# A change to a kernel

A Trainium2 kernel in raw Bass. Each change is traced through the code before it is run; then its result is given, and at the end why.

## The inputs

From the reference program:

~~~python
D_MODEL = 1024
BATCH = 1
SEQ = 512
DEPTH = 2
HEAD_DIM = 64
N_EVEN = (DEPTH + 1) // 2
N_ODD = DEPTH // 2
NORM_EPS = 1e-6
D_FF = ((8 * D_MODEL // 3 + 255) // 256) * 256
POOL_WINDOWS = (2, 4, 8, 16)
POOL_GROUPS = len(POOL_WINDOWS)
POOL_WIDTH = D_MODEL // 4
POOL_GC = POOL_WIDTH // POOL_GROUPS
ATTN_Q_HEADS = (3 * D_MODEL // 4) // HEAD_DIM
ATTN_KV_HEADS = ATTN_Q_HEADS // 3
GQA_GROUP = ATTN_Q_HEADS // ATTN_KV_HEADS
WINDOW = 128
ATTN_BLOCK = 128
ROPE_THETA = 10000.0
EVEN_IN = POOL_WIDTH + (ATTN_Q_HEADS + 2 * ATTN_KV_HEADS) * HEAD_DIM
EVEN_MIX = POOL_WIDTH + ATTN_Q_HEADS * HEAD_DIM
CONV_CH = D_MODEL // 2
CONV_K = 31
SSM_INNER = D_MODEL
SSM_HEAD_DIM = 64
SSM_HEADS = SSM_INNER // SSM_HEAD_DIM
SSM_GROUPS = 4
SSM_STATE = 128
SSM_CONV = 4
SSM_CHUNK = 128
SSM_XBC = SSM_INNER + 2 * SSM_GROUPS * SSM_STATE
ODD_IN = 2 * CONV_CH + SSM_INNER + SSM_XBC + 2 * SSM_HEADS
ODD_MIX = CONV_CH + SSM_INNER
GRID_W = 64
Q_BLOCK = 128
EPS = 1e-6
def setup_inputs(seed=0):
    out = dict(first_inputs(seed))
    for name, value in second_inputs(seed + 1).items():
        if name != "x":
            out[name + "_2"] = value
    return out
def setup_inputs(seed=0):
    import zlib
    import numpy as np
    out = dict(_drawn_inputs(seed))
    spreads = {}
    factors = {'ev_sink': 8.0,
     'cv_ln_b': 4.383,
     'ssm_conv_b': 2.782,
     'q_norm_g_2': 7.412,
     'k_norm_g_2': 7.501,
     'q_a_norm_g_2': 5.779}
    for name, (base, spread) in spreads.items():
        noise = np.random.default_rng([zlib.crc32(name.encode()), seed]).standard_normal(out[name].shape)
        drawn = base * np.exp(spread * noise) if base else spread * noise
        out[name] = jnp.asarray(drawn.astype(out[name].dtype))
    for name, factor in factors.items():
        out[name] = (out[name] * factor).astype(out[name].dtype)
    return out
~~~

## The kernel

This version passes the check below. Parts that the changes do not touch are left out, as marked.

~~~python
from collections import namedtuple
from contextlib import ExitStack
import concourse.bass as bass
import numpy as np
from concourse import mybir
P = 128
S = 512
D = 1024
KD = D // P
F = 2816
NF = F // P
EPS = 1e-6
# ... lines 13 to 25 left out
ACCS = 5
STAT, SPREAD = 5, 6
TURNED, HEADS = 5, (4, 7)
BEHIND = 3
# ... lines 30 to 62 left out
SH, SG, SN = 16, 4, 128
# ... lines 64 to 68 left out
RAWS = 5
# ... lines 70 to 74 left out
class Counts:
    def __init__(self):
        self.blocks = 0
        self.tiles = 0
# ... lines 79 to 84 left out
        self.units = 0
        self.heads = 0
# ... lines 87 to 91 left out
    def copy(self):
        k = Counts()
        k.blocks, k.tiles, k.hidden, k.sums, k.squares = self.blocks, self.tiles, self.hidden, self.sums, self.squares
        k.norms, k.xr, k.xn, k.units, k.heads = self.norms, self.xr, self.xn, self.units, self.heads
# ... lines 96 to 126 left out
def build(nc, t, stop=99):
    with ExitStack() as ctx:
# ... lines 129 to 148 left out
        red = sb("red", [P, 4, 12])
# ... lines 150 to 164 left out
        e_tab, e_wg, e_small, e_nsink, e_mask, e_ident, _, e_pw, e_u, e_a, e_qk, e_v, m_hi, m_lo = over(
# ... lines 166 to 175 left out
        o_tab, o_small, o_a, o_r, o_dt, o_nr, o_mask, identb, o_r3, o_part, o_pick, _, o_x, o_b, o_c, o_xt, o_z, o_g, o_cv = over(
            "hh", *odd_fixed, ("o_xt", [P, 4, D], F32), ("o_z", [P, KD, S], F32), ("o_g", [P, CONV_T, S], F32),
            ("o_cv", [P, CONV_T, S], F32))
        y_lo, _, z_hi, g_hi = over("hh", *[(n + "_", s, d) for n, s, d in odd_fixed[:-2]], ("y_lo", [P, 2, SG, S], F32R),
# ... lines 180 to 187 left out
        b_tab, b_small, c_hi, c_lo, b_qk, b_va, b_rot, _, b_qn, b_qr, b_kn, b_kr, b_vb = over(
# ... lines 189 to 193 left out
        qk_lo, _, qn_lo, _, kn_lo = over("hh", *[(n + "_l", s, d) for n, s, d in tab2 + head2], ("qk_lo", [P, RAWS, S], F32R),
                                         ("qk_gap", [P, 3 * S], F32), ("qn_lo", [P, 4, S], F32R), ("qr_gap", [P, 2 * S], F32),
                                         ("kn_lo", [P, 4, S], F32R))[4:]
        (ya_hi, ya_lo, b_turned, yb_hi, yb_lo, mm_hi, mm_lo) = over(
            "hh", *[(n + "_", s, d) for n, s, d in tab2], ("ya_hi", [P, 4, S], F32R), ("ya_lo", [P, 4, S], F32R),
# ... lines 199 to 203 left out
        extra_raw = over("hh", *[(n + "_", s, d) for n, s, d in hidden], ("extra_raw", [P, 7, 1024], F32))[-1]
# ... lines 205 to 212 left out
        bank = [ctx.enter_context(nc.psum_tensor(f"bank{i}", [P, S], F32)) for i in range(8)]
# ... lines 214 to 217 left out
        blocks_done, acc_drained = sem("blocks_done"), sem("acc_drained")
# ... lines 219 to 241 left out
        attended, head_rounded, head_split = sem("attended"), sem("head_rounded"), sem("head_split")
# ... lines 243 to 264 left out
        widths, done, lo_slot, hi_slot, nth_load, lo_before, hi_before, pooled_up_to, not_before, parts_of = ([] for _ in range(10))
# ... lines 266 to 271 left out
        def drained(n):
            return ACCS + n + 1
# ... lines 274 to 320 left out
        def rest_block(pool, g):
            name, b, sums, _ = parts_of[g] or (None, 0, 0, 0)
# ... lines 323 to 332 left out
        def idle_pe(pe, to, n):
            for _ in range(n):
# ... lines 335 to 418 left out
        def grow_dve(dve, ch, e, gain, y, low):
# ... lines 420 to 432 left out
            for i in range(2 * KD):
# ... lines 434 to 439 left out
                if i == 5:
                    post_rstd_dve(dve, e, 1)
                    dve.wait_ge(acc_drained, drained(e.tiles - 1))
# ... lines 443 to 621 left out
        def y_act(act, c, m, y):
            act.wait_ge(sum_used, c.sums + m + 1)
            act.wait_ge(acc_drained, drained(c.tiles + m))
            act.activation(sq[:, m % 2, :], y[:, m, :], ACT.Square).then_inc(y_squared, 1)
        def load_sqrt(act):
            act.activation(red[:, 0, 11:12], meancol[:, 0:1], ACT.Sqrt)
# ... lines 628 to 688 left out
        def turn_dve(dve, e, gain, late, low):
            late(2)
            for i in range(2 * KD):
# ... lines 692 to 698 left out
                if i == 3:
                    late(4)
# ... lines 701 to 741 left out
        def read_wait(q, prod, g):
            if prod in (3, 4) or (prod, g) == (2, 1):
                return acc_drained, drained(q.out + out_tile(q.final, prod, g))
# ... lines 745 to 839 left out
        def mlp_act(act, c, e, kind):
            hn = c.hidden
            def root(q, n):
                for j in range(q.wide * n, q.wide * (n + 1)):
                    round_ahead(act, q.block(j))
                act.wait_ge(acc_drained, drained(q.acc(q.wide * n)))
# ... lines 846 to 898 left out
        def mlp_dve(dve, c, kind):
# ... lines 900 to 945 left out
            def drain_up(q, n):
                if kind == "ffn":
# ... lines 948 to 956 left out
                    dve.wait_ge(acc_drained, drained(q.acc(2 * n + 1)))
# ... lines 958 to 1048 left out
        def attend_pe(pe, c, units, turned, fill, early, ready, freed=()):
            n = len(units)
            for s in range(n + BEHIND + 1):
# ... lines 1052 to 1078 left out
                if 0 <= s - BEHIND < n:
                    u, g = units[s - BEHIND], c.units + s - BEHIND
# ... lines 1081 to 1100 left out
                if 0 <= s - BEHIND - 1 < n:
                    u, g = units[s - BEHIND - 1], c.units + s - BEHIND - 1
                    pe.wait_ge(copied_a, g + 1)
                    pe.wait_ge(copied_b, g + 1)
                    hd = c.heads + u["head"]
                    if u["n"] == 0 and hd >= 2:
                        pe.wait_ge(head_split, hd - 1)
                    if s - BEHIND - 1 in ready:
                        pe.wait_ge(*ready[s - BEHIND - 1])
                    many = u["keys"] // P
                    for j in range(many):
                        for side in range(2):
                            mm = pe.matmul(bank[HEADS[hd % 2]][side * HD:(side + 1) * HD, u["n"] * P:(u["n"] + 1) * P],
# ... lines 1114 to 1116 left out
        def attend_dve(dve, ch, c, units, turned, early=()):
            n = len(units)
            for s in range(n + BEHIND + 3):
                if s in early:
                    early[s]()
                if s < n:
                    u, g = units[s], c.units + s
                    r = red[:, g % 4, :]
# ... lines 1125 to 1137 left out
                if 0 <= s - 1 < n:
                    u, g = units[s - 1], c.units + s - 1
                    r = red[:, g % 4, :]
# ... lines 1141 to 1144 left out
                if 0 <= s - BEHIND < n:
                    u, g = units[s - BEHIND], c.units + s - BEHIND
# ... lines 1147 to 1150 left out
                e = s - BEHIND - 2
                if 0 <= e < n and units[e]["n"] == 3:
                    u, hd = units[e], c.heads + units[e]["head"]
                    dve.wait_ge(head_rounded, hd + 1)
                    dve.tensor_tensor(u["lo"], bank[HEADS[hd % 2]][:], u["hi"].bitcast(F32), ALU.subtract)\
                       .then_inc(head_split, 1)
        def attend_act(act, c, units, turned, extra=()):
            n = len(units)
            for s in range(n + BEHIND + 2):
                if 0 <= s - BEHIND < n:
                    u, g = units[s - BEHIND], c.units + s - BEHIND
# ... lines 1162 to 1166 left out
                if s < n:
                    u, g = units[s], c.units + s
                    r = red[:, g % 4, :]
# ... lines 1170 to 1182 left out
                e = s - BEHIND - 1
                if 0 <= e < n and units[e]["n"] == 3:
                    u, g, hd = units[e], c.units + e, c.heads + units[e]["head"]
                    act.wait_ge(attended, g + 1)
                    act.activation(u["hi"], bank[HEADS[hd % 2]][:], ACT.Copy).then_inc(head_rounded, 1)
        def attend_pool(pool, c, units, extra=()):
            for s, u in enumerate(units):
# ... lines 1190 to 1194 left out
                pool.tensor_tensor(p, p, red[:, g % 4, 8:10].unsqueeze(2).broadcast_to([P, 2, u["keys"]]), ALU.mult)\
                    .then_inc(probs_scaled, 1)
        def attend_end(c, units):
            c.units += len(units)
            c.heads += len(units) // 4
# ... lines 1200 to 1246 left out
        def even_pe(pe, c, e):
# ... lines 1248 to 1260 left out
            def turn_value(i):
                pe.wait_ge(acc_drained, drained(c.tiles + EVEN_TILES.index(("val", i))))
                for m in range(4):
                    mm = pe.transpose(bank[HEADS[i]][:, m * P:(m + 1) * P], e_vt[:, i, m * P:(m + 1) * P], ident[:])
                mm.then_inc(side_done, 1)
            def second_value():
                turn_value(0)
                products(pe, bank[HEADS[1]][:], take_block(pe, k), *xs_of(xh, xl, KD), True, True)
            pe.wait_ge(acc_drained, drained(val_tile))
# ... lines 1270 to 1280 left out
            def pooled_part():
                pe.wait_ge(head_split, c.heads + len(units) // 4 - 1)
                pe.wait_ge(w_rest, rest_done(B + OPEN - 1))
                columns_of((0,))
            attend_pe(pe, c, units, even_turned, {len(units) + BEHIND - 1: pooled_part, len(units) + BEHIND: lambda: columns_of((1,))},
                      {2: second_value, 3: lambda: turn_value(1)},
                      {0: (acc_drained, drained(val_tile + 1)), 4: (acc_drained, drained(val_tile + 3))})
            pe.wait_ge(head_split, c.heads + len(units) // 4 - 1)
            columns_of(range(2, KD - 1))
            pe.wait_ge(head_split, c.heads + len(units) // 4)
# ... lines 1291 to 1319 left out
        def even_dve(dve, ch, c):
# ... lines 1321 to 1325 left out
            def pools(i):
                dve.wait_ge(acc_drained, drained(c.tiles + 1))
# ... lines 1328 to 1342 left out
            def drain_value(i):
                dve.wait_ge(blocks_done, block_done(c.blocks + 10 + i))
                src = bank[HEADS[1] if i else (c.tiles + EVEN_TILES.index(("val", 0))) % ACCS][:]
                dve.tensor_tensor(e_vt[:, i, :], src, factor, ALU.mult).then_inc(acc_drained, 1)
            def copy_value(i):
                dve.wait_ge(side_done, c.at("side") + 3 + i)
                dve.tensor_copy(e_v[:, i, :], bank[HEADS[i]][:]).then_inc(acc_drained, 1)
# ... lines 1350 to 1391 left out
        GLUS = [n for n in range(2 * CONV_T + 1) if n != STEPS_AT]
# ... lines 1393 to 1415 left out
        def odd_pool(pool, c):
# ... lines 1417 to 1448 left out
            pool.wait_ge(acc_drained, drained(c.tiles + len(ORDER_ODD) - 1))
# ... lines 1450 to 1491 left out
        def odd_pe(pe, c, e):
# ... lines 1493 to 1520 left out
            pe.wait_ge(acc_drained, drained(T - 2))
# ... lines 1522 to 1534 left out
            def scan(p, half):
                head, st = units[2 * p]
                out, wide = bank[outs[head // 2 % 2]], S - st * P
                if half == 0:
# ... lines 1539 to 1541 left out
                    if p == 1:
                        pe.wait_ge(acc_drained, drained(T - 1))
# ... lines 1544 to 1552 left out
            for s in range(n + LAG):
# ... lines 1554 to 1557 left out
                u, late = divmod(s + 1, 4)
                if late == 0 and u < n // 4:
# ... lines 1560 to 1569 left out
                elif late == 2 and u in (MEAN_K, SPREAD_K):
# ... lines 1571 to 1629 left out
        def odd_act(act, c):
# ... lines 1631 to 1638 left out
            for at, (kind, n) in enumerate(ORDER_ODD):
# ... lines 1640 to 1658 left out
                if n in GLUS and GLUS.index(n) % 2 == 1:
                    i = GLUS.index(n) // 2
                    act.wait_ge(acc_drained, drained(T + at))
# ... lines 1662 to 1669 left out
                elif n > 2 * CONV_T + 16:
# ... lines 1671 to 1673 left out
                    act.wait_ge(acc_drained, drained(T + at))
# ... lines 1675 to 1715 left out
            act.wait_ge(acc_drained, drained(T + len(ORDER_ODD) - 1))
# ... lines 1717 to 1733 left out
        def odd_dve(dve, ch, c):
# ... lines 1735 to 1758 left out
            for at, (kind, n) in enumerate(ORDER_ODD):
# ... lines 1760 to 1768 left out
                if kind == "ta":
                    dve.wait_ge(side_done, side + 1)
                    dve.tensor_copy(o_at, src[:, 0:P]).then_inc(acc_drained, 1)
                    dve.wait_ge(acc_drained, drained(T + at))
                    dve.scalar_tensor_tensor(out=o_bt, in0=o_at, scalar=-1.0, in1=o_at, op0=ALU.mult, op1=ALU.min).then_inc(dt_arg, 1)
                    continue
                if kind == "tb":
# ... lines 1776 to 1778 left out
                    dve.wait_ge(acc_drained, drained(T + at))
# ... lines 1780 to 1790 left out
                if kind == "tc":
# ... lines 1792 to 1794 left out
                    dve.wait_ge(acc_drained, drained(T + at))
                    continue
                dve.wait_ge(blocks_done, block_done(B + n))
                if n in GLUS:
                    i, gate = divmod(GLUS.index(n), 2)
                    dst = work[:, i % 2, :] if gate else o_g[:, i, :]
                    dve.tensor_tensor(dst, src[:], factor, ALU.mult).then_inc(acc_drained, 1)
                    if gate:
# ... lines 1803 to 1808 left out
                    for _ in range(3 if n >= 4 else 0):
# ... lines 1810 to 1834 left out
                elif n == STEPS_AT:
                    dve.tensor_tensor(A, src[0:32, :], factor[0:32, :], ALU.mult).then_inc(acc_drained, 1)
                    dve.wait_ge(acc_drained, drained(T + at))
                    dve.tensor_scalar(A, A, o_small[0:32, DTB:DTB + 1], None, ALU.add).then_inc(dt_arg, 1)
                else:
                    i = n - 2 * CONV_T - 17
                    dve.tensor_tensor(o_z[:, i, :], src[:], factor, ALU.mult).then_inc(acc_drained, 1)
                    for _ in range((6, 2, 6, 6, 6, 6, 6, 7)[i]):
# ... lines 1843 to 1851 left out
            cb, outs, _ = scan_banks(T2)
# ... lines 1853 to 1918 left out
        ORDER2 += [("sum", GK), ("qk", 1), ("spread", RAWS), ("spread", RAWS + 1), ("rot", 0)]
        ORDER2 += [("qk", 2), ("spread", 4), ("sum", GQ), ("rot", 1), ("qk", 3), ("rot", 4), ("sum", GQ + 1)]
        ORDER2 += [("kr", 0), ("sum", GQ + 2), ("rot", 2), ("va", 0), ("sum", GQ + 3), ("rotkr", 0)]
        ORDER2 += [("upr", 0), ("rot", 3), ("upr", 1), ("turn", 0), ("upn", 0), ("rotup", 0), ("upn", 1), ("rotup", 1)]
        ORDER2 += [("upn", 2), ("upn", 3)] + [("kn", i) for i in range(4)]
        STEPS2 = ("sum", "add")
        TILES2 = [item for item in ORDER2 if item[0] not in STEPS2]
        UPS2 = [item for item in ORDER2 if item[0] in ("upr", "upn")]
        ROTS2 = [item for item in ORDER2 if item[0] in ("rot", "rotkr", "rotup")]
        SIDES2 = 3 + 1
        UP_TILES = (2, 2, 2)
        def mix2_blocks():
            return [1024] * len(LINS2) + [n * QR * P for n in UP_TILES] + [1024, 1024] + [1024] * (3 * KD) + [1024] * KD
        GROUPED_HI = {4: hi_a[:, 0, :], 0: hi_a[:, 1, :], 1: hi_a[:, 2, :], 2: hi_a[:, 3, :], 3: hi_b[:, 4, :]}
        SPLITS = 5
        LATENTS = [(b_qn, qn_lo, 0, hi_b[:, 0, :]), (b_kn, kn_lo, 0, hi_b[:, 1, :]), (b_qn, qn_lo, 1, hi_b[:, 2, :]), (b_kn, kn_lo, 1, hi_b[:, 3, :]),
                   (b_qn, qn_lo, 2, hi_a[:, 0, :]), (b_kn, kn_lo, 2, hi_a[:, 1, :]), (b_qn, qn_lo, 3, hi_a[:, 2, :]), (b_kn, kn_lo, 3, hi_a[:, 3, :])]
        LATENT_AT = (2, 3, 4, 5, 18, 19, 20, 21)
        ROPES = [b_kr[:], b_qr[:, 0, :], b_qr[:, 1, :]]
        ROPE_AT = (7, 9, 11)
        def passes(q_hi, q_lo, k_hi, k_lo):
            return ((q_hi, k_hi), (q_hi, k_lo), (q_lo, k_hi))
        def grouped_units():
            halves = (slice(0, HD), slice(HD, P))
            return [dict(passes=[passes(GROUPED_HI[j][half, n * P:(n + 1) * P], qk_lo[half, j, n * P:(n + 1) * P],
                                        GROUPED_HI[4][half, :], qk_lo[half, 4, :]) for half in halves],
                         split=(grouped_split, j + 2) if n == 0 else None,
                         opens=True, closes=True, joint=None, head=j,
                         keys=S, col=8 * j + 2 * n, n=n, nsink=None, masks=[],
                         v=[[b_va[:, m * P + half.start:m * P + half.stop] for m in range(4)] for half in halves],
                         hi=ya_hi[:, j, :], lo=ya_lo[:, j, :])
                    for j in range(4) for n in range(4)]
        def latent_units():
            halves = (slice(0, HD), slice(HD, P))
            rows = [slice(32 * i, 32 * i + 32) for i in range(4)]
            return [dict(passes=[passes(LATENTS[2 * j][3][half, n * P:(n + 1) * P], qn_lo[half, j, n * P:(n + 1) * P],
                                        LATENTS[2 * j + 1][3][half, :], kn_lo[half, j, :]) for half in halves],
                         split=(latent_split, 2 * j + 2) if n == 0 else None,
                         opens=j % 2 == 0, closes=j % 2 == 1, head=4 + j,
                         joint=[passes(rope_hi[r, 1 + j // 2, n * P:(n + 1) * P], rope_lo[r, 1 + j // 2, n * P:(n + 1) * P],
                                       rope_hi[r, 0, :], rope_lo[r, 0, :]) for r in rows] if j % 2 == 0 else None,
                         ropes=2 + j // 2,
                         keys=S, scale=QK ** -0.5, col=None, n=n, nsink=None, masks=[],
                         v=[[b_vb[:, j, m * P + side * HD:m * P + (side + 1) * HD] for m in range(4)] for side in range(2)],
                         hi=yb_hi[:, j, :], lo=yb_lo[:, j, :])
                    for first in (0, 2) for n in range(4) for j in (first, first + 1)]
        mix2_turned = [tmp, b_turned]
        def mix2_sp(sp, c, i):
            def tables():
                sp.wait_ge(blocks_done, block_done(c.blocks - 1))
                sp.dma_start(b_tab[:], t["tab_b"]).then_inc(tables_loaded, 16)
                sp.dma_start(b_small[:, 0:24], t["b_small"][i]).then_inc(tables_loaded, 16)
            g = c.blocks
            stream_sp(sp, g, t["b_in"][i], len(LINS2), RING - 1, tables)
            g += len(LINS2)
            w = QR * P
            for b, n in enumerate(UP_TILES):
                load(sp, g + b, t["b_up"][i][:, 2 * b * w:(2 * b + n) * w])
            g += 3
# ... lines 1978 to 1986 stand in the diff
            c.squares += GQ + 4
            c.add("std", 2)
            c.add("rstd2", 2)
            c.xn += QR + KR
            attend_end(c, grouped_units())
            attend_end(c, latent_units())
            c.tiles += 4 * KD
            c.add("tables", 1)
            out_end(c)
        def stat_cols(i):
            return slice(8 * i, 8 * i + 8) if i < RAWS else slice(8 * RAWS + 4 * (i - RAWS), 8 * RAWS + 4 * (i - RAWS) + 4)
        def b_sq(q):
            return work[:, 3 + q % 5, :]
        b_vt = work[:, 1, :]
        ROOTS2 = {GK: slice(32, 48), GQ + 3: slice(0, 32)}
        def rotated_tile(kind, i):
            if kind == "rotkr":
                return b_kr[:], ("kr", 0)
            if kind == "rotup":
                return b_qr[:, i, :], ("upr", i)
            return b_qk[:, i, :], ("qk", i) if i < 4 else ("spread", i)
        def mix2_pe(pe, c, e):
            k = c.copy()
            k.blocks += FIRST
            kn_block = vb_block = None
            def sums(s):
                if s < GK:
                    pe.wait_ge(c_added, 2 * c.at("tables") + s + 1)
                    src, col, mean = b_sq(0 if s == CQ else QR), stat_cols(RAWS + s).start, 2 + s
                else:
                    q = QR + KR + s - GK
                    pe.wait_ge(x_squared, c.at("sq") + q + 1)
                    src, col = b_sq(q), stat_cols(NORMS2[q][1]).start
                for n in range(4):
                    tok = slice(n * P, (n + 1) * P)
                    if s < GK:
                        mm = pe.matmul(bank[STAT][:, col + n:col + n + 1], src[:, tok], meancol[:, mean:mean + 1],
                                       start=s == 0 and n == 0, stop=True, skip_group_check=True)
                    else:
                        mm = pe.matmul(bank[STAT][:, col + 2 * n:col + 2 * n + 2], src[:, tok], meancol[:, 4:6],
                                       start=False, stop=True, skip_group_check=True)
                mm.then_inc(squares_summed, 1)
            n = -1
            for kind, i in ORDER2:
                if kind == "sum":
                    sums(i)
                if kind in STEPS2:
                    continue
                n += 1
                tile = c.tiles + n
                out = bank[tile % ACCS][:]
                if kind in ("qk", "cq", "kv", "kr", "va"):
                    if n >= FIRST:
                        project(pe, k, tile, [xs_of(xh, xl, KD)])
                elif kind == "turn":
                    pe.wait_ge(acc_drained, acc_free(tile))
                    pe.wait_ge(acc_drained, drained(c.tiles + TILES2.index(("va", 0))))
                    for m in range(4):
                        mm = pe.transpose(out[:, m * P:(m + 1) * P], b_vt[:, m * P:(m + 1) * P], ident[:])
                    mm.then_inc(side_done, 1)
                elif kind == "spread":
                    pe.wait_ge(acc_drained, acc_free(tile))
                    pe.wait_ge(rstd2_ready, c.at("rstd2") + 1)
                    col = stat_cols(i).start
                    for m in range(4):
                        if i >= RAWS:
                            mm = pe.transpose(out[:, m * P:(m + 1) * P], stat[:, 0, col + m:col + m + 1].to_broadcast([P, P]), ident[:])
                            continue
                        for side in range(2):
                            r = stat[:, 0, col + 2 * m + side:col + 2 * m + side + 1].to_broadcast([P, HD])
                            mm = pe.matmul(out[side * HD:(side + 1) * HD, m * P:(m + 1) * P], r, ident[:], start=True, stop=True)
                    mm.then_inc(side_done, 1)
                elif kind in ("rot", "rotkr", "rotup"):
                    src, made = rotated_tile(kind, i)
                    turn = b_rot[:] if kind == "rot" and i < 4 else b_tab[:, ROT_A:ROT_A + P] if kind == "rot" else \
                        b_tab[:, ROT_B:ROT_B + P]
                    pe.wait_ge(acc_drained, acc_free(tile))
                    pe.wait_ge(acc_drained, drained(c.tiles + TILES2.index(made)))
                    pe.wait_ge(tables_loaded, 48 + 32 * (c.at("tables") + 1))
                    pe.matmul(out, turn, src, start=True, stop=True).then_inc(side_done, 1)
                elif kind in ("upr", "upn"):
                    u = UPS2.index((kind, i))
                    pe.wait_ge(acc_drained, acc_free(tile))
                    if u == 0:
                        pe.wait_ge(xl_ready, c.xn + QR + KR)
                    if u % 2 == 0:
                        up_block = take_block(pe, k)
                    for q in range(QR):
                        at = (u % 2 * QR + q) * P
                        wh, wl = hi_of(up_block, slice(at, at + P)), lo_of(up_block, slice(at, at + P))
                        pe.matmul(out, wh, c_hi[:, q, :], start=q == 0, stop=False)
                        pe.matmul(out, wh, c_lo[:, q, :], start=False, stop=False)
                        mm = pe.matmul(out, wl, c_hi[:, q, :], start=False, stop=q == QR - 1)
                    mm.then_inc(blocks_done if u % 2 else up_done, 1)
                elif kind == "kn":
                    pe.wait_ge(acc_drained, acc_free(tile))
                    if i == 0:
                        kn_block = take_block(pe, k)
                    for q in range(KR):
                        at = (i * KR + q) * P
                        wh, wl = hi_of(kn_block, slice(at, at + P)), lo_of(kn_block, slice(at, at + P))
                        pe.matmul(out, wh, c_hi[:, QR + q, :], start=q == 0, stop=False)
                        pe.matmul(out, wh, c_lo[:, QR + q, :], start=False, stop=False)
# ... lines 2090 to 2098 stand in the diff
                for i in (first, first + 1):
                    tok, out = slice(i * P, (i + 1) * P), bank[HEADS[i % 2]][:]
                    if i == 0:
                        pe.wait_ge(acc_drained, last_in(HEADS[0]))
                    if i >= 2:
                        pe.wait_ge(vb_copied, 4 * c.at("tables") + i - 1)
                    for q in range(KR):
                        wh, wl = (of(vb_block, slice(q * S, (q + 1) * S)) for of in (hi_of, lo_of))
                        pe.matmul(out, c_hi[:, QR + q, tok], wh, start=q == 0, stop=False)
# ... lines 2108 to 2125 stand in the diff
                slot = take_block(pe, k)
                for q, (hi, lo) in enumerate(((ya_hi, ya_lo), (yb_hi, yb_lo))):
                    pe.wait_ge(acc_drained, acc_free(k.tiles))
                    out = bank[k.tiles % ACCS][:]
                    for j in range(4):
                        if m == 0 and (q, j) == (1, 3):
                            pe.wait_ge(head_split, c.heads + len(units) // 4)
                        at = (4 * q + j) * P
                        wh, wl = hi_of(slot, slice(at, at + P)), lo_of(slot, slice(at, at + P))
                        pe.matmul(out, wh, hi[:, j, :], start=j == 0, stop=False)
                        pe.matmul(out, wh, lo[:, j, :], start=False, stop=False)
                        mm = pe.matmul(out, wl, hi[:, j, :], start=False, stop=j == 3)
                    if q:
                        mm.then_inc(blocks_done, 1)
                    k.tiles += 1
            slots = []
            pe.wait_ge(merged_split, KD * (c.at("tables") + 1) - 1)
            for q in range(2):
                pe.wait_ge(acc_drained, acc_free(k.tiles + q))
                slots.append(take_block(pe, k))
                for j in range(KD - 1):
                    three(pe, bank[(k.tiles + q) % ACCS][:], slots[q], j, mm_hi[:, j, :], mm_lo[:, j, :], j == 0, False)
            pe.wait_ge(merged_split, KD * (c.at("tables") + 1))
            for q in range(2):
                three(pe, bank[(k.tiles + q) % ACCS][:], slots[q], KD - 1, mm_hi[:, KD - 1, :], mm_lo[:, KD - 1, :], False, True)\
                    .then_inc(blocks_done, 1)
            k.tiles += 2
            out_pe(pe, k, e, [xs_of(mm_hi, mm_lo, KD)], 2)
        def round_grouped(act, i):
            act.activation(GROUPED_HI[i], b_qk[:, i, :], ACT.Copy).then_inc(grouped_rounded, 1)
        def mix2_act(act, c, layer):
            g = c.blocks
            T = c.tiles
            n = -1
            for kind, i in ORDER2:
                if kind == "sum" and i in ROOTS2:
                    act.wait_ge(squares_summed, c.squares + i + 1)
                    act.activation(stat[:, 0, ROOTS2[i]], bank[STAT][:, ROOTS2[i]], ACT.Sqrt, bias=EPS).then_inc(std_ready, 1)
                if kind in STEPS2:
                    continue
                n += 1
                if (kind, i) == ("rotup", 0):
                    act.wait_ge(rotated, c.at("rotated") + ROTS2.index(("rot", 3)) + 1)
                    round_grouped(act, 4)
                    round_grouped(act, 0)
                if (kind, i) == ("kn", 1):
                    act.wait_ge(rotated, c.at("rotated") + len(ROTS2))
                    for q in (1, 2, 3):
                        round_grouped(act, q)
                if (kind, i) in LINS2 or (kind in ("upr", "upn") and UPS2.index((kind, i)) % 2 == 0) or (kind, i) == ("kn", 0):
                    round_ahead(act, g + (1 if g < c.blocks + OPEN else 0))
                    g += 1
                if kind in ("qk", "cq", "kv"):
                    q = NORMS2.index((kind, i))
                    act.wait_ge(acc_drained, drained(T + n))
                    if q >= 5:
                        act.wait_ge(squares_summed, c.squares + (CQ if q < 5 + QR else KV) + 1)
                    dst = b_qk[:, i, :] if kind == "qk" else c_raw[:, i if kind == "cq" else QR + i, :]
                    act.activation(b_sq(q), dst, ACT.Square).then_inc(x_squared, 1)
                elif kind == "spread" and i >= RAWS:
                    for q in range(QR if i == RAWS else KR):
                        j = q if i == RAWS else QR + q
                        if q == (QR if i == RAWS else KR) - 1:
                            act.wait_ge(acc_drained, drained(T + n))
                        else:
                            act.wait_ge(cn_ready, (QR + KR - 2) * c.at("tables") + (q if i == RAWS else QR - 1 + q) + 1)
                        act.activation(c_hi[:, j, :], tmp[:, j % 2, :], ACT.Copy).then_inc(xh_ready, 1)
            k = c.copy()
            def round_latent(j):
                src, _, at, to = LATENTS[j]
                act.activation(to, src[:, at, :], ACT.Copy).then_inc(latent_rounded, 1)
            extra = {at: (lambda j=j: round_latent(j)) for j, at in enumerate(LATENT_AT)}
            def round_rope(j):
                act.activation(rope_hi[:, j, :], ROPES[j], ACT.Copy).then_inc(rope_rounded, 1)
            extra.update({at: (lambda j=j: round_rope(j)) for j, at in enumerate(ROPE_AT)})
            extra[0] = lambda at=g: round_ahead(act, at)
# ... lines 2202 to 2208 stand in the diff
                    round_ahead(act, g)
                    g += 1
                    act.wait_ge(acc_drained, drained(T + 4 * m + q))
                    act.activation(work[:, q, :], work[:, q, :], ACT.Sigmoid,
                                   bias=b_small[:, 8 + KD * q + m:9 + KD * q + m]).then_inc(gate_ready, 1)
                round_ahead(act, g)
                g += 1
                act.wait_ge(merged, G + m + 1)
                act.activation(mm_hi[:, m, :], work[:, 2, :], ACT.Copy).then_inc(merged_rounded, 1)
            k.tiles = T + 4 * KD
            out_act(act, k, 1, g, y)
        def mix2_pool(pool, c):
            L = c.at("tables")
            def split_grouped(i):
                if i == 1:
                    pool.wait_ge(grouped_split, SPLITS * L + 2)
                pool.wait_ge(grouped_rounded, SPLITS * L + i + 2)
                pool.tensor_tensor(qk_lo[:, i, :], b_qk[:, i, :], GROUPED_HI[i].bitcast(F32), ALU.subtract)\
                    .then_inc(grouped_split, 1)
            def split_latent(j):
                src, lo, at, hi = LATENTS[j]
                pool.wait_ge(latent_rounded, len(LATENTS) * L + j + 1)
                pool.tensor_tensor(lo[:, at, :], src[:, at, :], hi.bitcast(F32), ALU.subtract).then_inc(latent_split, 1)
            extra = {at + 2: (lambda j=j: split_latent(j)) for j, at in enumerate(LATENT_AT)}
            extra.update({at: (lambda i=at + 1: split_grouped(i)) for at in range(3)})
            def split_rope(j):
                pool.wait_ge(rope_rounded, len(ROPES) * L + j + 1)
                pool.tensor_tensor(rope_lo[:, j, :], ROPES[j], rope_hi[:, j, :].bitcast(F32), ALU.subtract).then_inc(rope_split, 1)
            extra.update({at + 2: (lambda j=j: split_rope(j)) for j, at in enumerate(ROPE_AT)})
            attend_pool(pool, c, grouped_units() + latent_units(), extra)
        def mix2_dve(dve, ch, c):
            T, B, L = c.tiles, c.blocks, c.at("tables")
            side, rots = c.at("side"), c.at("rotated")
            dve.wait_ge(tables_loaded, 48 + 32 * (L + 1))
            xn = c.xn
            n, lins = -1, 0
            for kind, i in ORDER2:
                if kind == "add":
                    first, many = (0, QR) if i == CQ else (QR, KR)
                    dve.wait_ge(x_squared, c.at("sq") + first + many)
                    for q in range(first + 1, first + many):
                        ins = dve.tensor_tensor(b_sq(first), b_sq(first), b_sq(q), ALU.add)
                        if q < first + many - 1:
                            ch.link(ins)
                    ins.then_inc(c_added, 1)
                if kind == "sum":
                    if i in ROOTS2:
                        dve.wait_ge(std_ready, c.at("std") + 1 + list(ROOTS2).index(i))
                        dve.reciprocal(stat[:, 0, ROOTS2[i]], stat[:, 0, ROOTS2[i]]).then_inc(rstd2_ready, 1)
                    if i == GQ + 3:
                        dve.wait_ge(rstd2_ready, c.at("rstd2") + 2)
                        ch.link(dve.tensor_scalar(stat[:, 1, 8:40], stat[:, 0, 0:32], -HD ** -0.5, None, ALU.mult))
                        ch.link(dve.tensor_scalar(stat[:, 0, 0:32], stat[:, 0, 0:32], HD ** -0.5, None, ALU.mult))
                if kind in STEPS2:
                    continue
                n += 1
                src = bank[(T + n) % ACCS]
                if (kind, i) in LINS2:
                    dve.wait_ge(blocks_done, block_done(B + lins))
                    lins += 1
# ... lines 2269 to 2278 left out
                    dve.tensor_tensor(b_vt, src[:], factor, ALU.mult).then_inc(acc_drained, 1)
                elif kind == "turn":
                    side += 1
                    dve.wait_ge(side_done, side)
                    dve.tensor_copy(b_va[:], src[:]).then_inc(acc_drained, 1)
                elif kind == "spread" and i < RAWS:
                    side += 1
                    dve.wait_ge(side_done, side)
                    dve.scalar_tensor_tensor(out=b_qk[:, i, :], in0=b_qk[:, i, :], scalar=b_small[:, 1:2], in1=src[:],
                                             op0=ALU.mult, op1=ALU.mult).then_inc(acc_drained, 1)
                elif kind == "spread":
                    side += 1
                    dve.wait_ge(side_done, side)
                    many = QR if i == RAWS else KR
                    for q in range(many):
                        j = q if i == RAWS else QR + q
                        if j >= 2:
                            dve.wait_ge(xl_ready, xn + j - 1)
                        dve.scalar_tensor_tensor(out=tmp[:, j % 2, :], in0=c_raw[:, j, :], scalar=b_small[:, 2 + j:3 + j],
                                                 in1=src[:], op0=ALU.mult, op1=ALU.mult)\
                           .then_inc(acc_drained if q == many - 1 else cn_ready, 1)
                        dve.wait_ge(xh_ready, xn + j + 1)
                        dve.tensor_tensor(c_lo[:, j, :], tmp[:, j % 2, :], c_hi[:, j, :].bitcast(F32), ALU.subtract)\
                           .then_inc(xl_ready, 1)
                    dve.wait_ge(xl_ready, xn + j + 1)
                elif kind in ("rot", "rotkr", "rotup"):
                    side, rots = side + 1, rots + 1
                    dst, _ = rotated_tile(kind, i)
                    cos, sin = (COS_A, SIN_A) if kind == "rot" else (COS_B, SIN_B)
                    dve.wait_ge(side_done, side)
                    dve.wait_ge(rotated, rots - 1)
                    dve.tensor_tensor(work[:, 0, :], src[:], b_tab[:, sin:sin + S], ALU.mult).then_inc(acc_drained, 1)
                    if kind == "rot" and i < 4:
                        dve.wait_ge(x_squared, c.at("sq") + NORMS2.index(("qk", i)) + 1)
                        ch.link(dve.scalar_tensor_tensor(out=dst, in0=dst, scalar=b_small[:, 0:1],
                                                         in1=b_tab[:, COS_A:COS_A + S], op0=ALU.mult, op1=ALU.mult))
                    else:
                        ch.link(dve.tensor_tensor(dst, dst, b_tab[:, cos:cos + S], ALU.mult))
                    dve.tensor_tensor(dst, dst, work[:, 0, :], ALU.add).then_inc(rotated, 1)
                elif kind in ("upr", "upn"):
                    u = UPS2.index((kind, i))
                    if u % 2:
                        dve.wait_ge(blocks_done, block_done(B + len(LINS2) + u // 2))
                    else:
                        dve.wait_ge(up_done, 6 * L + u // 2 + 1)
                    dve.tensor_copy(b_qr[:, i, :] if kind == "upr" else b_qn[:, i, :], src[:]).then_inc(acc_drained, 1)
                elif kind == "kn":
                    if i == 3:
                        dve.wait_ge(blocks_done, block_done(B + len(LINS2) + 3))
                    else:
                        dve.wait_ge(up_done, 6 * L + 3 + i + 1)
                    dve.tensor_copy(b_kn[:, i, :], src[:]).then_inc(acc_drained, 1)
                    if i < 2:
                        j = (4, 0)[i]
                        dve.wait_ge(grouped_rounded, SPLITS * L + i + 1)
                        dve.tensor_tensor(qk_lo[:, j, :], b_qk[:, j, :], GROUPED_HI[j].bitcast(F32), ALU.subtract)\
                           .then_inc(grouped_split, 1)
            k = c.copy()
            def values(first):
                for i in (first, first + 1):
# ... lines 2339 to 2346 stand in the diff
                    dve.wait_ge(blocks_done, block_done(g + 3 * m + q))
                    dve.tensor_tensor(work[:, q, :], bank[(T + 4 * m + q) % ACCS][:], factor, ALU.mult).then_inc(acc_drained, 1)
                dve.wait_ge(gate_ready, 2 * (G + m) + 2)
                dve.wait_ge(blocks_done, block_done(g + 3 * m + 2))
                if G + m:
                    dve.wait_ge(merged_split, G + m)
                dve.tensor_tensor(work[:, 2, :], work[:, 0, :], bank[(T + 4 * m + 2) % ACCS][:], ALU.mult).then_inc(acc_drained, 1)
                dve.tensor_tensor(work[:, 3, :], work[:, 1, :], bank[(T + 4 * m + 3) % ACCS][:], ALU.mult).then_inc(acc_drained, 1)
                dve.wait_ge(acc_drained, drained(T + 4 * m + 3))
                dve.tensor_tensor(work[:, 2, :], work[:, 2, :], work[:, 3, :], ALU.add).then_inc(merged, 1)
                dve.wait_ge(merged_rounded, G + m + 1)
                dve.tensor_tensor(mm_lo[:, m, :], work[:, 2, :], mm_hi[:, m, :].bitcast(F32), ALU.subtract)\
                   .then_inc(merged_split, 1)
            k.tiles = T + 4 * KD
            out_dve(dve, ch, k, 1, g + 3 * KD, y)
        PHASES = [("ffn", 0), ("even", 0), ("ffn", 1), ("ffn", 2), ("odd", 0), ("ffn", 3),
                  ("mix2", 0), ("ffn2", 0), ("mix2", 1), ("ffn2", 1)][:stop]
        def plan():
            lo_user, hi_user, loads = {}, {}, {}
            lo_ring = hi_ring = summed = split = 0
            def add(width, part=None, lo=None, hi=None, loads_it=True, pooled=True, before=0, hi_after=None):
                nonlocal lo_ring, hi_ring
                g = len(widths)
                if lo is None:
                    lo, lo_ring = lo_ring % RING, lo_ring + 1
                if hi is None:
                    hi, hi_ring = hi_ring % RING, hi_ring + 1
                widths.append(width)
                parts_of.append(part)
                done.append(g + 1)
                lo_slot.append(lo)
                hi_slot.append(hi)
                lo_before.append(lo_user.get(lo))
                hi_before.append(hi_user.get(hi) if hi_after is None else hi_after)
                not_before.append(before)
                if loads_it:
                    loads[lo] = loads.get(lo, 0) + 1
                nth_load.append(loads.get(lo, 0))
                pooled_up_to.append((pooled_up_to[-1] if g else 0) + pooled)
                lo_user[lo] = hi_user[hi] = g
            for kind, _ in PHASES:
                if kind not in PARTS:
                    for width in {"even": [1024] * 20, "odd": [1024] * ODD_LINS + [1024, 512] * KD, "mix2": mix2_blocks()}[kind]:
                        add(width)
                    continue
                start = len(widths)
                for p, nf in enumerate(PARTS[kind]):
                    final = p == len(PARTS[kind]) - 1
                    for _ in range((nf + LEAD[kind] * ((p == 0) - final)) * WIDE[kind]):
                        add(1024)
                    first = len(widths)
                    for name, b in DOWN_BLOCKS:
                        slot = EXTRA.get((name, b))
                        open_at = 0
                        if p == 0 and slot is not None:
                            open_at = start + FIRST if kind == "ffn" or slot == LO_SLOTS - 1 else start
                        add(S * min(2, nf // 2 - 2 * b), (name, b, summed, split), slot, EXTRA_HI.get((name, b)) if final else None,
                            name not in MADE, (name, b) not in SPLIT_BY_DVE, open_at,
                            first - 1 if final and (name, b) in EXTRA_HI else None)
# ... lines 2406 to 2413 left out
        MODES = [FIRST_PHASE] + [AFTER_MLP if kind in PARTS else AFTER_MIXER for kind, _ in PHASES[:-1]]
# ... lines 2415 to 2422 left out
        def _(sp):
# ... lines 2424 to 2442 left out
        def _(pool):
# ... lines 2444 to 2471 left out
        def _(pe):
# ... lines 2473 to 2492 left out
        def _(act):
# ... lines 2494 to 2518 left out
        def _(dve):
# ... lines 2520 to 2536 left out
            for n, (kind, i) in enumerate(PHASES):
                pre_dve(dve, ch, c, ROWS[kind, i], MODES[n], prev)
                pre_end(c, MODES[n])
                if kind in PARTS:
                    late = mlp_dve(dve, c, kind)
# ... lines 2542 to 2548 left out
                prev = ROWS[kind, i] + 1, late if kind in PARTS else o_y if kind == "odd" else y
# ... lines 2550 to 2595 left out
def lay_out(a):
    r = {}
    r["x"] = np.ascontiguousarray(a["x"][0].T.reshape(KD, P, S).transpose(1, 0, 2))
    gate, up, down = a["ffn_w_gate"], a["ffn_w_up"], a["ffn_w_down"]
    r["ffn_up"] = np.stack([np.stack([tiles_of(gate[l, i]), tiles_of(up[l, i])], 1).reshape(2 * NF, P, D)
# ... lines 2601 to 2640 left out
    ins, ups, kvs, gates, outs, smalls, fup, fdown = ([] for _ in range(8))
# ... lines 2642 to 2675 left out
~~~

## The check

Each version is built for the chip and then run in the instruction-level simulator with its race detector on. The run must end, and the outputs must be finite and agree with the reference within bounds. A version can fail by a data race, a semaphore race, a deadlock, NaN or inf, wrong values, a read of memory that it has not written, or a refusal by the build. The simulator fills memory that was never written with NaN and refuses most reads of bytes that still belong to an earlier tile. The race detector takes semaphore waits and drains, with what follows from them, as order. Queue order serves between TensorE's matmuls and transposes, except in the row-tile case below; on another engine it does not order a compute instruction's write after an earlier compute instruction's read, whatever the distance. It also counts as data races, when nothing orders them, two engines on one PSUM bank and 32-partition quadrant, reads included; two matmuls from different row tiles of one tiling mode into one bank and quadrant; and two Pool instructions in which different Q7 cores both read or both write the same 16 partitions, the cores being counted from each operand's start partition. A wait on an engine's compute instruction covers its earlier compute instructions. Most reads of SBUF or PSUM bytes last written under another tensor's name are refused, padding included.

## Change 1, to the kernel above

~~~diff
--- before.py
+++ after.py
@@ -1978,9 +1978,12 @@
             stream_sp(sp, g, t["b_kv"][i], 2)
             stream_sp(sp, g + 2, t["b_gates"][i], 3 * KD)
             stream_sp(sp, g + 2 + 3 * KD, t["b_out"][i], KD)
+        def spare(c):
+            past = -(c.tiles + len(TILES2)) % ACCS
+            return past if past <= 2 else 0
         def mix2_end(c):
             c.blocks += len(mix2_blocks())
-            c.tiles += len(TILES2)
+            c.tiles += len(TILES2) + spare(c)
             c.add("side", SIDES2 + len(ROTS2))
             c.add("rotated", len(ROTS2))
             c.add("sq", len(NORMS2))
@@ -2090,9 +2093,10 @@
                         mm = pe.matmul(out, wl, c_hi[:, QR + q, :], start=False, stop=q == KR - 1)
                     mm.then_inc(blocks_done if i == 3 else up_done, 1)
             pe.wait_ge(rotated, c.at("rotated") + len(ROTS2))
-            k.tiles = c.tiles + len(TILES2)
+            end = c.tiles + len(TILES2)
+            k.tiles = end + spare(c)
             def last_in(b):
-                return drained(k.tiles - 1 - (k.tiles - 1 - b) % ACCS)
+                return drained(end - 1 - (end - 1 - b) % ACCS)
             units = grouped_units() + latent_units()
             vb_block = take_block(pe, k)
             def values(first):
@@ -2108,18 +2112,15 @@
                         pe.matmul(out, c_hi[:, QR + q, tok], wl, start=False, stop=False)
                         mm = pe.matmul(out, c_lo[:, QR + q, tok], wh, start=False, stop=q == KR - 1)
                     mm.then_inc(blocks_done if i == 3 else vb_done, 1)
-            late = k.tiles % ACCS in HEADS
             def gate():
-                if k.tiles % ACCS in HEADS:
-                    pe.wait_ge(head_split, c.heads + len(units) // 4 - 1)
                 project(pe, k, k.tiles, [xs_of(xh, xl, KD)])
                 k.tiles += 1
-            attend_pe(pe, k, units, mix2_turned, {len(units) + BEHIND: gate} if late else
+            attend_pe(pe, k, units, mix2_turned,
                       {len(units) + BEHIND - 1: gate, len(units) + BEHIND: gate}, {2: lambda: values(0), 3: lambda: values(2)},
                       {0: (vb_copied, 4 * c.at("tables") + 3), 4: (vb_copied, 4 * c.at("tables") + 4)},
                       {0: max(last_in(0), last_in(1)), 1: max(last_in(2), last_in(3))})
             for m in range(KD):
-                for _ in range(2 if m else 1 if late else 0):
+                for _ in range(2 if m else 0):
                     gate()
                 if m == 0:
                     pe.wait_ge(head_split, c.heads + len(units) // 4 - 1)
@@ -2202,7 +2203,7 @@
             g += 1
             act.activation(red[:, 0, 11:12], meancol[:, 0:1], ACT.Exp)
             attend_act(act, k, grouped_units() + latent_units(), mix2_turned, extra)
-            T += len(TILES2)
+            T += len(TILES2) + spare(c)
             G = KD * c.at("tables")
             for m in range(KD):
                 for q in range(2):
@@ -2339,8 +2340,12 @@
                     dve.wait_ge(*((blocks_done, block_done(B + len(LINS2) + 4)) if i == 3 else (vb_done, 3 * L + i + 1)))
                     dve.tensor_copy(b_vb[:, :, i * P:(i + 1) * P], bank[HEADS[i % 2]][:].rearrange("p (j v) -> p j v", v=P))\
                        .then_inc(vb_copied, 1)
+            if spare(c):
+                dve.wait_ge(acc_drained, drained(T + len(TILES2) - 1))
+            for n in range(spare(c)):
+                dve.memset(red[:, 2 + n, 11:12], 0.0).then_inc(acc_drained, 1)
             attend_dve(dve, ch, k, grouped_units() + latent_units(), mix2_turned, {2: lambda: values(0), 3: lambda: values(2)})
-            T += len(TILES2)
+            T += len(TILES2) + spare(c)
             G, g = KD * L, B + len(LINS2) + 5
             for m in range(KD):
                 for q in range(2):
~~~

### Trace

1. The diff, hunk by hunk.
 - New `spare(c)`: `past = -(c.tiles + len(TILES2)) % ACCS`, kept if at most 2. `mix2_end` adds it to `c.tiles`.
 - `mix2_pe`: `end` is the old tile end, `k.tiles = end + spare(c)`, and `last_in` counts from `end`.
 - `late` and the `head_split` wait inside `gate` go. Two gates always fill steps `n+BEHIND-1` and `n+BEHIND`, and the m = 0 loop adds none.
 - `mix2_act`: `T` moves by the spare.
 - `mix2_dve`: a wait for the last tile, then up to two memsets of `red[:, 2 + n, 11:12]`, each raising `acc_drained`. `T` moves by the spare.

2. Which residues occur? Several waits imply QR = 3 and KR = 2: `4*KR*P = 1024` for the kn block, and `q >= 5` as the first latent square. LINS2 is then 12 tiles (5 qk, 3 cq, 2 kv, kr, va). Spreads are 3 and the turn 1, which agrees with `SIDES2 = 3 + 1`. ROTS2 is 8, ups 6, kn 4, so TILES2 is 34. The entry value of `c.tiles` depends on lines left out, so all five residues of `end % 5` need tracing.

3. `spare` by residue. End 0: spare 0, gates in banks 0 and 1. End 1: -1 % 5 = 4, so spare 0, banks 1 and 2. End 2: 3, so spare 0, banks 2 and 3. End 3: spare 2, banks 0 and 1. End 4: spare 1, banks 0 and 1. Neither early gate lands in bank 4, the only accumulator bank in `HEADS = (4, 7)`.

4. Does a later tile reach bank 4 while a head is in it? Start 0: tiles 0 to 3 use banks 0 to 3, and the first gate of m = 1 uses bank 4. Start 1: the second product of m = 0 uses bank 4. Start 2: the first product uses it. All of these come after `pe.wait_ge(head_split, c.heads + len(units) // 4 - 1)` at m = 0. There are 32 units, so 8 heads, and the wait is for c.heads + 7: heads 0 to 6 are split. If `c.heads` is even (the even phase's 12 query heads at two per head tile give 6, and each mix2 adds 8), head 7 is in bank 7 and head 6, the last in bank 4, has been split. The split reads after `head_rounded`, so both the ACT and DVE reads are covered. The removed wait inside `gate` is not missed.

5. Early gates against scores. The `freed` argument pairs banks (0, 1) and (2, 3) with units 0 and 1, so unit 31 scores in 2 and 3, unit 30 in 0 and 1. For end 3 and 4 the gates now go to 0 and 1 at steps 34 and 35, whose last scores are unit 30's, turned at step 33 after its probabilities were made. That is the less recent pair. The turned wait itself is in lines left out. For end 1 and 2, the banks are what the old code used.

6. Accumulator waits. `acc_free(tile)` is left out; from `drained(n) = ACCS + n + 1` it should amount to tile - 5 drained. With spare 2 the first gate is tile end+2 and needs end-3, its own bank's last real tile. Tile end+5 would need the drain of tile end, supplied by the first memset; tile end+6 that of the second. No PE write exists for these two tiles, so nothing needs reading from their banks.

7. Is the count still unambiguous? `dve.wait_ge(acc_drained, drained(T + len(TILES2) - 1))` stands before `T` is changed, so T is still `c.tiles`, and all 34 real increments have arrived first. The memsets then bring the value to drained(end) and drained(end+1). The VectorE queue is strict FIFO by the Trainium skill's page on the PSUM buffer, and both increments come from that engine. `values` raises `vb_copied`, not `acc_drained`, so the next increment is the first gate drain at drained(end+spare). ACT waits `drained(T + 4*m + q)` with the moved T and gets the same number.

8. Does `last_in` still name real tiles? For end % 5 = 4 and b = 4: (end - 1 - 4) % 5 = 4, giving tile end - 5, which is the last in bank 4. For b = 3 it gives end - 1. Using `end` rather than `k.tiles` keeps it from naming a dummy. The two freed waits and the bank 4 wait in `values(0)` remain right.

9. The memset operands. `red` is [P, 4, 12], so slots 2 and 3, column 11, lie inside it; a one-column fp32 SBUF memset is legal on VectorE. The printed ACT dummies write `red[:, 0, 11:12]`, another slot, and Pool reads columns 8 to 9. Could a prior reader of column 11 race? A reader of an earlier attention is separated by that phase's head and tile waits, since DVE has already waited for this phase's last tile. Whether lines left out use column 11 of slots 2 and 3 cannot be seen, but nothing else printed does.

10. Agreement of the counts. `c.tiles += len(TILES2) + spare(c)` evaluates `spare` before `c.tiles` is stored. PE, ACT and DVE each call it on the unmodified c of the phase. `k.tiles = T + 4 * KD` in ACT and DVE equals PE's end + spare + 32. Later phases see a shifted residue, yet printed users index with `% ACCS`.

11. Can the earlier gate hang? For end 4 the old code issued one gate at step 35; now gates stand at 34 and 35. Does the second need a block that ACT rounds only after `attend_act`, which waits for the last `attended`? ACT calls `round_ahead` for the 16 blocks before the value block, and once more at `extra[0]`; how far ahead it rounds and where `fill` stands within the step are left out. The old code used the same pair of gates for every residue but 4, in the same block order, and an ACT stream that does not depend on `late`. The printed lines show no cycle, though this one is not settled by them.

12. Weighing. The counts, banks and head waits agree on all residues. The riskiest new access is the m = 1 gate in bank 4 without its own wait, closed by the `head_split` wait at m = 0. What remains is rounding order at step 35 and a hidden use of `red` column 11. The forecast is that the version runs to the end with the right values.

Verdict before the run: it passes the check (chance of passing: 77 in 100).

### Result

The version passed the check.

## Why change 1 passed

A near version failed with a data race:

~~~text
PsumBankConflict: PSUM bank conflict (core 0): Activation READ(bank4) and the earlier PE WRITE(bank4) both use PSUM bank 4, partitions 0-31, and nothing orders them: the earlier instruction is PE instruction #10812 and engine Activation is only synchronized with PE instructions through #10810.
Prior Instruction I-17121 :  PE Matmult out=[dt.float32@bank4_set:[[512, 128], [1, 512]]] in=[dt.float32r@xl_set:[[4096, 128], [1, 512]], dt.float32r@w_hi_set+3072:[[6144, 128], [1, 128]]] start_tensor_calc=False stop_tensor_calc=False tile_size=(128, 128) tile_position=(0, 0) 
[cut]
~~~

From that version to this one:

~~~diff
--- before.py
+++ after.py
@@ -1980,5 +1980,6 @@
             stream_sp(sp, g + 2 + 3 * KD, t["b_out"][i], KD)
         def spare(c):
-            return 1 if (c.tiles + len(TILES2)) % ACCS in HEADS else 0
+            past = -(c.tiles + len(TILES2)) % ACCS
+            return past if past <= 2 else 0
         def mix2_end(c):
             c.blocks += len(mix2_blocks())
@@ -2342,5 +2343,6 @@
             if spare(c):
                 dve.wait_ge(acc_drained, drained(T + len(TILES2) - 1))
-                dve.memset(red[:, 3, 11:12], 0.0).then_inc(acc_drained, 1)
+            for n in range(spare(c)):
+                dve.memset(red[:, 2 + n, 11:12], 0.0).then_inc(acc_drained, 1)
             attend_dve(dve, ch, k, grouped_units() + latent_units(), mix2_turned, {2: lambda: values(0), 3: lambda: values(2)})
             T += len(TILES2) + spare(c)
~~~

The removed `pe.wait_ge(head_split, c.heads + len(units) // 4 - 1)` in `gate` kept an early gate off bank 4 while that bank still held a head. The two gates now go out at steps 34 and 35 with no such wait, so safety rests on their bank numbers. `past if past <= 2 else 0` gives starts 0, 1, 2, 0, 0 for ends 0 to 4, so the pair takes banks 0 and 1, 1 and 2, or 2 and 3. Bank 4 comes up again only after the wait that remains at m = 0.

The near version skipped a tile only where the end was in `HEADS`, which is residue 4. At residue 3 its second gate would land in bank 4. Its message shows that: a PE matmul reading `xl_set` and writing bank 4, and an Activation read of bank 4 with nothing ordering them. The read is likely `act.activation(u["hi"], bank[HEADS[hd % 2]][:], ACT.Copy)` of the next-to-last head, since the message names no source line.

The two memsets raise `acc_drained` once for each skipped tile, so the counts still match. The bank and quadrant rule is the check's, and the Trainium skill's page on the PSUM buffer states the same hazard for the chip.

The trace in hindsight. The forecast was right. Steps 3 and 4 decided it: residue 3 gets spare 2, and the first use of bank 4 follows the m = 0 wait. One point of step 2 is false: `q >= 5` is not the first latent square. The latent squares come first, as `first, many = (0, QR) if i == CQ else (QR, KR)` and `q = QR + KR + s - GK` show, so with the five latent squares of the trace's own numbers `q >= 5` begins the `qk` squares. QR = 3 in step 2 stays a guess, since `q >= 5` does not give it. The verdict does not rest on it, because steps 3 and 4 cover every residue. Step 5 rests on the unprinted turned wait, step 6 on the unprinted `acc_free`, step 9 on unprinted uses of `red`, and step 11 on the unprinted `round_ahead` and place of `fill`. The pass settles the step 11 doubt about a hang and the step 9 doubt about column 11 for the residues that this kernel runs. Residues it does not reach are not run.

To carry over. When a wait that guards a shared PSUM bank is replaced by skipping tile numbers, compute the bank of every unguarded tile for each residue, not only of the first one, and check that each skipped number still gets its increment.
